# A change to a kernel

A Trainium2 kernel in Tile. Each change is traced through the code before it is run; then its result is given, and at the end why.

## The inputs

From the reference program:

~~~python
D_MODEL = 1024
BATCH = 1
SEQ = 256
DEPTH = 2
GRID_W = 64
CTX_LEN = 256
ROPE_THETA = 10000.0
NORM_EPS = 1e-6
SUBLN_EPS = 1e-5
LN_EPS = 1e-5
Q_BLOCK = 128
A_GROUPS = 8
A_WIDTH = D_MODEL // 2
A_GROUP_DIM = A_WIDTH // A_GROUPS
A_CHUNK = 128
B_HEADS = 4
B_HEAD_DIM = 64
B_V_DIM = 2 * B_HEAD_DIM
B_WIDTH = B_HEADS * B_V_DIM
B_QK = B_HEADS * 2 * B_HEAD_DIM
EVEN_IN = 3 * A_WIDTH + 2 * B_QK + 2 * B_WIDTH
EVEN_MIX = A_WIDTH + B_WIDTH
EVEN_SPLITS = (A_WIDTH, 2 * A_WIDTH, 3 * A_WIDTH, 3 * A_WIDTH + B_QK,
               3 * A_WIDTH + 2 * B_QK, 3 * A_WIDTH + 2 * B_QK + B_WIDTH)
C_HEADS = 8
C_NOPE = 128
C_ROPE = 64
C_V = 128
C_Q_RANK = 256
C_KV_RANK = 128
C_WIDTH = C_HEADS * C_V
ODD_IN = C_Q_RANK + C_KV_RANK + C_ROPE + C_WIDTH
ODD_SPLITS = (C_Q_RANK, C_Q_RANK + C_KV_RANK, C_Q_RANK + C_KV_RANK + C_ROPE)
N_EVEN = (DEPTH + 1) // 2
N_ODD = DEPTH // 2
F32 = jnp.float32
HEAD_DIM = 64
HEADS_A = 8
HEADS_B = 8
HEADS_C = 8
WIDTH = HEADS_A * HEAD_DIM
def setup_inputs(seed=0):
    out = dict(first_inputs(seed))
    for name, value in second_inputs(seed + 1).items():
        if name != "x":
            out[name + "_2"] = value
    return out
def setup_inputs(seed=0):
    import zlib
    import numpy as np
    out = dict(_drawn_inputs(seed))
    spreads = {}
    factors = {'norm_w': 8.0,
     'ada_b': 5.768,
     'a_bs': 8.0,
     'a_ln_w': 8.0,
     'a_ln_b': 8.0,
     'b_lq1': 8.0,
     'b_lk1': 4.053,
     'b_lq2': 189.136,
     'b_lk2': 8.0,
     'b_subln_w': 8.0,
     'c_q_norm_w': 8.0,
     'c_wq_b': 2.697,
     'c_kv_norm_w': 8.0,
     'final_w': 2.702,
     'norm_gain_2': 4.118,
     'forget_bias_2': 2.866}
    for name, (base, spread) in spreads.items():
        noise = np.random.default_rng([zlib.crc32(name.encode()), seed]).standard_normal(out[name].shape)
        drawn = base * np.exp(spread * noise) if base else spread * noise
        out[name] = __import__('jax').numpy.asarray(drawn.astype(out[name].dtype))
    for name, factor in factors.items():
        out[name] = (out[name] * factor).astype(out[name].dtype)
    return out
~~~

## The kernel

This version passes the check below. Parts that the changes do not touch are left out, as marked.

~~~python
import math
from collections import deque
from contextlib import ExitStack
import numpy as np
import concourse.bass as bass
import concourse.tile as tile
from concourse import mybir
from concourse._compat import with_exitstack
import concourse._compat as _compat
def _warn_once_fixed(msg, *args, **kwargs):
    kwargs.pop("level", None)
    pass
_compat.warn_once_per_call_stack = _warn_once_fixed
_compat.log.warn_once_per_call_stack = _warn_once_fixed
try:
    import concourse.bass as _b
    _b.log.warn_once_per_call_stack = _warn_once_fixed
except Exception:
    pass
FT = mybir.dt.float32
FR = mybir.dt.float32r
AF = mybir.ActivationFunctionType
OP = mybir.AluOpType
AX = mybir.AxisListType
D = 1024
S = 256
NT = S // 128
KD = D // 128
BIG = 1e30
LOW = -2e38
GONE = -3e38
TOPK = 64
def _units(w):
    k, n = w.shape
    return w.reshape(k // 256, 2, 128, n // 512, 512).transpose(3, 0, 2, 1, 4).reshape(n // 512, k // 256, 128, 1024)
def _unit1(w):
    k, n = w.shape
    return w.reshape(k // 256, 2, 128, n).transpose(0, 2, 1, 3).reshape(k // 256, 128, 2 * n)
def _fcol(v):
    return v.reshape(-1, 128).T
def _consts():
# ... lines 42 to 58 left out
    def tok(t):
        return t.reshape(NT, 128, -1).transpose(1, 0, 2).reshape(128, -1)
    big = np.concatenate([np.eye(128, dtype=f32), cmask, ctri, up, tok(cosl), tok(sinl), tok(cos2), tok(sin2)], axis=1)
    sel = np.tile(np.eye(2, dtype=f32), (2, 1))
    return big, sel
def _layout(i):
    i = {k: np.asarray(v) for k, v in i.items()}
    o = {}
    o["x"] = i["x"][0].reshape(NT, 128, D)
    o["ctx"] = i["ctx"][0].reshape(NT, 128, D)
    o["cc"] = np.stack([_fcol(i["c"][0]), _fcol(i["c_ctx"])], axis=2)
    o["cols"] = np.concatenate([_fcol(i["norm_w"][0]), _fcol(i["norm_w"][1]), _fcol(i["ada_b"][0]), _fcol(i["ada_b"][1]),
# ... lines 71 to 81 left out
    o["fb"] = i["forget_bias_2"]
    o["ew_out"] = _units(i["even_w_out"][0])
    ow = i["odd_w_in"][0]
    o["ow_in"] = _unit1(ow[:, :448])
    o["ow_z"] = _units(ow[:, 448:])
    wq = i["c_wq_b"][0].reshape(256, 8, 192)
    o["wq"] = _units(np.concatenate([wq[:, :, :128].reshape(256, 1024), wq[:, :, 128:].reshape(256, 512)], axis=1))
# ... lines 89 to 100 left out
def kernel_body(ctx: ExitStack, tc: tile.TileContext, A, out):
    nc = tc.nc
    v_, s_, g_, pe = nc.vector, nc.scalar, nc.gpsimd, nc.tensor
    def pool(name, bufs, space=None):
        kw = {"space": space} if space is not None else {}
        return ctx.enter_context(tc.tile_pool(name=name, bufs=bufs, **kw))
# ... lines 107 to 117 left out
    NHL = 12
    nbuf = {"t1": 6, "t2": 7, "t4": 4, "t8": 8, "a4": 2}
    def T(tag, shape, name="t", dt=FT):
        return (e8 if tag == "t8" else wk).tile(shape, dt, tag=tag, bufs=nbuf[tag], name=name)
    def bc(ap, shape):
        return ap.to_broadcast(shape)
    def tt(eng, o, a, b, op):
        eng.tensor_tensor(o, a, b, op=op)
    def split(src, shape, hi, lo):
        s_.copy(hi, src)
        tt(v_, lo, src, hi.bitcast(FT), OP.subtract)
    def load_unit(ap, n=1024, lo_eng=None, parts=2):
        raw = wp.tile([128, 1024], FT, tag="raw", bufs=4)
        nc.sync.dma_start(raw[:, :n], ap)
        out = []
        m = n // parts
        for c in range(parts):
            hi = wp.tile([128, 512], FR, tag="hi", bufs=NHL, name="hi")
            lo = wp.tile([128, 512], FR, tag="lo", bufs=NHL, name="lo")
            src = raw[:, c * m:(c + 1) * m]
            s_.copy(hi[:, :m], src)
            tt((lo_eng or (v_, v_))[c], lo[:, :m], src, hi[:, :m].bitcast(FT), OP.subtract)
            out.append((hi, lo))
        return out
# ... lines 142 to 144 left out
    AHEAD = 4
    def stage(loads, fn, r=None):
        main.append((loads, fn, r))
    def pump(n=None):
        if n is None:
# ... lines 150 to 162 left out
    def later(fn):
        deferred.append(fn)
    def flush():
        while deferred:
            deferred.pop(0)()
    def drain():
        flush()
        while bg:
            pump(1)
    def run_main(pre=()):
        pre = list(pre)
        for i, (loads, fn, r) in enumerate(main):
            units = pre + [ld() for ld in loads[len(pre):]]
            pre = [ld() for ld in main[i + 1][0][:AHEAD]] if i + 1 < len(main) else []
            if r is not None:
                rate[:2] = r if isinstance(r, tuple) else (r, 1)
            fn(units)
    def loads(ap, n=1024, g=0):
        e = [[(g_ if (2 * u + c) % 4 in ((), (1,), (1, 3), (1, 2, 3), (0, 1, 2, 3))[g] else v_) for c in range(2)]
             for u in range(ap.shape[0])]
        return [(lambda u=u: load_unit(ap[u], n, e[u])) for u in range(ap.shape[0])]
    def mm3(o, lh, ll, rh, rl, first, last):
        pe.matmul(o, lh, rh, start=first, stop=False)
        pe.matmul(o, lh, rl, start=False, stop=False)
        pe.matmul(o, ll, rh, start=False, stop=last)
    def pcopy(o, a, i):
        if i % 2:
            v_.tensor_copy(o, a)
        else:
            s_.copy(o, a)
    def proj_tok(units, n, xts, evac, c0=0, n1=None):
        n1 = n if n1 is None else n1
        for xh, xl, t0, t in xts:
            ps = pm.tile([128, 512], FT, tag="mm")
            o = ps[:, :n1 - c0]
            nk = 2 * len(units)
            for k in range(nk):
                hi, lo = units[k // 2][k % 2]
                mm3(o, xh[:, k, t0:t0 + 128], xl[:, k, t0:t0 + 128], hi[:, c0:n1], lo[:, c0:n1],
                    k == 0, k == nk - 1)
            flush()
            evac(t, o)
            pump()
    def proj_feat(units, xh, xl, evac, c=0):
        nk = 2 * len(units)
        for cb in range(4):
            ps = pm.tile([128, 512], FT, tag="mm")
            o = ps[:, :S]
            for k in range(nk):
                hi, lo = units[k // 2][k % 2]
                b = cb * 128
                mm3(o, hi[:, b:b + 128], lo[:, b:b + 128], xh[:, k, :], xl[:, k, :], k == 0, k == nk - 1)
            flush()
            evac(c * 4 + cb, o)
            pump()
    cs = cst.tile([128, 384 + 128 + 256 + 256 + 64], FT, name="cs")
    ident = cst.tile([128, 128], FT, name="ident")
    sel = cst.tile([4, 2], FT, name="sel")
    cols = cst.tile([128, 16 + 48 + 8], FT, name="cols")
    cc = cst.tile([128, 8, 2], FT, name="cc")
    nrm = cst.tile([128, 384], FT, name="nrm")
    lrow = T("t2", [128, 384], "lrow")
    ln = T("t4", [128, 1024], "ln")
    s_.dma_start(cc, A["cc"])
    s_.dma_start(ident, A["const"][:, 0:128])
    s_.dma_start(sel, A["sel"])
    s_.dma_start(cols, A["cols"])
    start_units = {}
    def ld0(j):
        start_units["a", j] = [load_unit(A["ada0"][j, u], lo_eng=((g_, g_), (v_, v_))[u]) for u in range(2)]
    def ldw(u):
        start_units["w", u] = load_unit(A["ew_in"][1, u])
    h = {nm: T("t8", [128, NT, D], "h_" + nm) for nm in ("x", "ctx")}
    nc.sync.dma_start(h["x"][:, 0, :], A["x"][0])
    ld0(0)
    for nm, t in (("x", 1), ("ctx", 0), ("ctx", 1)):
        nc.sync.dma_start(h[nm][:, t, :], A[nm][t])
    cmask = cs[:, 0:384]
    ctri = cs[:, 384:512]
    up = cs[:, 512:768]
    ones = cst.tile([128, 128], FR, name="ones")
    cosl = cs[:, 768:896].rearrange("p (t d) -> p t d", t=NT)
    sinl = cs[:, 896:1024].rearrange("p (t d) -> p t d", t=NT)
    cos2 = cs[:, 1024:1056].rearrange("p (t d) -> p t d", t=NT)
    sin2 = cs[:, 1056:1088].rearrange("p (t d) -> p t d", t=NT)
    ln_w, ln_b, subln = ln[:, 0:512], ln[:, 512:1024], lrow[:, 0:128]
    qnw, kvnw = nrm[:, 0:256], nrm[:, 256:384]
    mhalf = cst.tile([128, 8], FT, name="mhalf")
    v_.memset(mhalf, -0.5)
    def rsqrt_mean(ssq, n, width, eps):
        ms = sm.tile([128, 8], FT, tag="ms")
        v_.tensor_scalar(ms[:, :n], ssq, 1.0 / width, eps, op0=OP.mult, op1=OP.add)
        r = sm.tile([128, 8], FT, tag="rs")
        tt(g_, r[:, :n], ms[:, :n], mhalf[:, :n], OP.pow)
        return r
    def junk():
        return wk.tile([128, 512], mybir.dt.bfloat16, tag="junk", bufs=1, name="junk")
    def sumsq(src, n):
        ssq = sm.tile([128, 1], FT, tag="ssq")
        s_.activation(junk()[:, :n], src, AF.Square, accum_out=ssq)
        return ssq
    ssqs = {}
    def half_ssq(key, c, src):
        if c == 0:
            ssqs[key] = sm.tile([128, 2], FT, tag="ssqh", bufs=6, name="ssqh")
        s_.activation(junk()[:, :512], src, AF.Square, accum_out=ssqs[key][:, c:c + 1])
    def rsqrt_halves(q, eps):
        ms = sm.tile([128, 1], FT, tag="msh", name="msh")
        v_.tensor_scalar(ms, q[:, 0:1], q[:, 1:2], 1.0 / D, op0=OP.add, op1=OP.mult)
        v_.tensor_scalar(ms, ms, eps, None, op0=OP.add)
        r = sm.tile([128, 1], FT, tag="rsh", name="rsh")
        tt(g_, r, ms, mhalf[:, 0:1], OP.pow)
        return r
    ccs = cst.tile([128, 8, 2], FT, name="ccs")
    s_.activation(ccs, cc, AF.Tanh, scale=0.5)
    v_.scalar_tensor_tensor(ccs, ccs, 1.0, cc, op0=OP.add, op1=OP.mult)
    v_.tensor_scalar(ccs, ccs, 0.5, None, op0=OP.mult)
    c4 = cst.tile([128, 8, 4], FR, name="c4")
    v_.tensor_copy(c4[:, :, 0:2], ccs)
    tt(v_, c4[:, :, 2:4], ccs, c4[:, :, 0:2].bitcast(FT), OP.subtract)
    mod = [cst.tile([128, 8, 2, 2], FT, name=f"mod{l}") for l in range(2)]
    gate = [None, None]
    def mod_write(l, k, p2):
        m = mod[l][:, k]
        for i in range(2):
            b = 16 + 24 * l + 8 * i + k
            v_.tensor_scalar(m[:, i, :], p2[:, i, :], cols[:, b:b + 1], None, op0=OP.add)
        v_.tensor_scalar(m[:, 1, :], m[:, 1, :], 1.0, cols[:, l * 8 + k:l * 8 + k + 1], op0=OP.add, op1=OP.mult)
    def ada_block(j):
        units = start_units.pop(("a", j))
        ps = pT.tile([128, 512], FT, tag="pt", name="ps_ada")
        for k in range(8):
            hi, lo = units[k // 4][k // 2 % 2]
            b = (k % 2) * 256
            pe.matmul(ps[0:4, 0:256], c4[:, k, :], hi[:, b:b + 256], start=k == 0, stop=False)
            pe.matmul(ps[0:4, 0:256], c4[:, k, :], lo[:, b:b + 256], start=False, stop=k == 7)
        row = T("t2", [5, 512], "row")
        s_.copy(row[0:4, 0:256], ps[0:4, 0:256])
        p2 = pO.tile([128, 2, 2], FT, tag="o")
        for i in range(2):
            pe.matmul(p2[:, i, :], row[0:4, i * 128:(i + 1) * 128], sel, start=True, stop=True)
        mod_write(0, j, p2)
    gcol = [cst.tile([128, 8, 2 - l], FT, name=f"gcol{l}") for l in range(2)]
    GG = (0, 0, 0, 0, 0, 0, 0)
    R2 = (0, 0, 1, 0, 1.5, 1.5, 0, 2)
    ADA_P = lambda n: False
    def ada_sums():
        cb = []
        for q in range(2):
            c = T("a4", [128, D], "cb")
            g_.dma_start(c, A["crow"][q].partition_broadcast(128))
            th = T("t4", [128, D], "th")
            s_.activation(th, c, AF.Tanh, scale=0.5)
            v_.scalar_tensor_tensor(c, th, 1.0, c, op0=OP.add, op1=OP.mult)
            s_.mul(c, c, 0.5)
            cb.append(c)
        yield
        for n in range(32):
            l, i, k = (0, 2, n) if n < 8 else (1, n // 8 - 1, n % 8)
            w = wp.tile([128, 1024], FT, tag="raw", bufs=4, name="adaw")
            nc.sync.dma_start(w, A["adaT"][n])
            for q in range(2 - l if i == 2 else 2):
                dst = mod[l][:, k, i, q:q + 1] if i < 2 else gcol[l][:, k, q:q + 1]
                if ADA_P(n):
                    p = T("t4", [128, D], "adap")
                    tt(g_, p, w, cb[q], OP.mult)
                    s_.activation(p, p, AF.Copy, accum_out=dst)
                else:
                    j = wk.tile([128, D], mybir.dt.bfloat16, tag="t2", bufs=nbuf["t2"], name="adaj")
                    v_.tensor_tensor_reduce(j, w, cb[q], 1.0, 0.0, OP.mult, OP.add, dst)
            if k == 7:
                o = mod[l][:, :, i, :] if i < 2 else gcol[l]
                b = 16 + 24 * l + 8 * i
                tt(v_, o, o, bc(cols[:, b:b + 8, None], o.shape), OP.add)
                if i == 1:
                    v_.scalar_tensor_tensor(o, o, 1.0, bc(cols[:, l * 8:l * 8 + 8, None], o.shape), op0=OP.add, op1=OP.mult)
            yield
    def make_gate(l):
        gate[l] = T("t8", [128, 2 - l, D], f"gate{l}")
        for q in range(2 - l):
            for c in range(2):
                dg = T("t2", [128, 4, 128], "dg")
                tt(v_, dg, bc(ident[:, None, :], [128, 4, 128]),
                   bc(gcol[l][:, c * 4:(c + 1) * 4, q:q + 1], [128, 4, 128]), OP.mult)
                dh, dl = (T("t2", [128, 512], "dgs", FR) for _ in range(2))
                df = dg.rearrange("p a b -> p (a b)")
                s_.copy(dh, df)
                tt(v_, dl, df, dh.bitcast(FT), OP.subtract)
                p2 = pS.tile([128, 512], FT, tag="s", name="p2")
                pe.matmul(p2, ones, dh, start=True, stop=False)
                pe.matmul(p2, ones, dl, start=False, stop=True)
                pcopy(gate[l][:, q, c * 512:(c + 1) * 512], p2, c)
                yield
    def norm_rows(src):
        for c in range(2):
            half_ssq("in", c, src[:, c * 512:(c + 1) * 512])
        r = rsqrt_halves(ssqs.pop("in"), 1e-6)
        xs = T("t4", [128, D], "xs")
        v_.tensor_scalar(xs, src, r, None, op0=OP.mult)
        return xs
    def modulate(src, k, l, q, X, sl):
        n = sl.stop - sl.start
        a, b = mod[l][:, k, 1, q:q + 1], mod[l][:, k, 0, q:q + 1]
        f = T("t1", [128, 256], "f")
        v_.tensor_scalar(f[:, :n], src, a, b, op0=OP.mult, op1=OP.add)
        s_.copy(X[0][:, k, sl], f[:, :n])
        tt(v_, X[1][:, k, sl], f[:, :n], X[0][:, k, sl].bitcast(FT), OP.subtract)
    def x_pair(nm, main=True):
        if main:
            return [xp.tile([128, KD, S], FR, tag=f"x{i}", name=f"x{i}_{nm}") for i in range(2)]
        return [T("t8", [128, KD, S], f"x{i}_{nm}", FR) for i in range(2)]
    def transpose_rows(xs, c):
        ps = pT.tile([128, 4, 128], FT, tag="pt")
        for j in range(4):
            pe.transpose(ps[:, j, :], xs[:, c * 512 + j * 128:c * 512 + (j + 1) * 128], ident)
        return ps
    raw_x = T("t8", [128, KD, S], "raw_x")
    raw_c = [T("a4", [128, KD // 2, S], "raw_c") for _ in range(2)]
    raw_t = {"x": lambda j: raw_x[:, j, :], "ctx": lambda j: raw_c[j % 2][:, j // 2, :]}
    ld0(1)
    ldw(0)
    for nm in ("x", "ctx"):
        for t in range(NT):
            xs = norm_rows(h[nm][:, t, :])
            for c in range(2):
                ps = transpose_rows(xs, c)
                sl = slice(t * 128, (t + 1) * 128)
                if nm == "x":
                    pcopy(raw_x[:, c * 4:(c + 1) * 4, sl], ps, c)
                else:
                    for p in range(2):
                        pcopy(raw_c[p][:, c * 2:c * 2 + 2, sl], ps[:, p::2, :], c)
    XL, XC = x_pair("l"), x_pair("c", False)
    xt4 = [(XL[0], XL[1], 0, 0), (XL[0], XL[1], 128, 1), (XC[0], XC[1], 0, 2), (XC[0], XC[1], 128, 3)]
    vn = T("t8", [128, 4, 512], "vn")
    ug = T("t8", [128, 4, 512], "ug")
    def ev_v(t, ps):
        s1 = sm.tile([128, 1], FT, tag="s1")
        s_.activation(vn[:, t, :], ps, AF.Gelu, accum_out=s1)
        mu = sm.tile([128, 1], FT, tag="mu")
        v_.tensor_scalar(mu, s1, 1.0 / 512, None, op0=OP.mult)
        v_.tensor_scalar(vn[:, t, :], vn[:, t, :], mu, None, op0=OP.subtract)
        ssq = sumsq(vn[:, t, :], 512)
        r = rsqrt_mean(ssq, 1, 512, 1e-5)
        v_.scalar_tensor_tensor(vn[:, t, :], vn[:, t, :], r[:, 0:1], ln_w, op0=OP.mult, op1=OP.mult)
        tt(v_, vn[:, t, :], vn[:, t, :], ln_b, OP.add)
    ps4 = [pm.tile([128, 512], FT, tag="mm", name=f"ps{t}") for t in range(3)]
    ps4.append(pS.tile([128, 512], FT, tag="s", name="ps3"))
    SK = 2
    for j in range(KD + SK):
# ... lines 413 to 416 left out
        if j < KD:
            ada_block(j)
            for q, (nm, X) in enumerate((("x", XL), ("ctx", XC))):
                modulate(raw_t[nm](j), j, 0, q, X, slice(0, S))
        if j >= SK:
# ... lines 422 to 430 left out
    def first(units):
        for t in range(4):
            ev_v(t, ps4[t])
        bg2.append(ada_sums())
    stage([], first)
    def ev_u(t, ps):
        s_.activation(ug[:, t, :], ps, AF.Gelu)
    def tok(n, xts, evac, **kw):
        return lambda units: proj_tok(units, n, xts, evac, **kw)
    stage(loads(A["ew_in"][0], g=GG[0]), tok(512, xt4, ev_u), (1, R2[5]))
    lam = cst.tile([128, 4], FT, name="lam")
    sub4 = cst.tile([128, 128], FT, name="sub4")
    lam_init = 0.8 - 0.6 * math.exp(-0.3 * 0)
    def make_lam(units):
        lj = T("t1", [128, 2, 64], "lj")
        for m in range(2):
            b = 128 + 128 * m
            tt(v_, lj[:, m, :], lrow[:, b:b + 64], lrow[:, b + 64:b + 128], OP.mult)
        v_.tensor_reduce(lam[:, 0:2], lj, axis=AX.X, op=OP.add)
        s_.activation(lam[:, 0:2], lam[:, 0:2], AF.Exp)
        tt(v_, lam[:, 2:3], lam[:, 0:1], lam[:, 1:2], OP.subtract)
        v_.tensor_scalar(lam[:, 2:3], lam[:, 2:3], -1.0, -lam_init, op0=OP.mult, op1=OP.add)
        v_.tensor_scalar(sub4, subln, 0.5 * (1.0 - lam_init), None, op0=OP.mult)
    stage([], make_lam)
    def rope64(dst, src, t, nh):
        n = nh * 64
        tmp = T("t2", [128, 512], "ropet")
        tt(v_, dst.rearrange("p (h d) -> p h d", d=64), src.rearrange("p (h d) -> p h d", d=64),
           bc(cosl[:, t, None, :], [128, nh, 64]), OP.mult)
        s5 = src.rearrange("p (h g a j) -> p h g a j", g=2, a=2, j=16)
        t5 = tmp[:, :n].rearrange("p (h g a j) -> p h g a j", g=2, a=2, j=16)
        sn = sinl[:, t, :].rearrange("p (g a j) -> p g a j", g=2, a=2)
        for a in range(2):
            tt(v_, t5[:, :, :, a, :], s5[:, :, :, 1 - a, :], bc(sn[:, None, :, a, :], [128, nh, 2, 16]), OP.mult)
        tt(v_, dst, dst, tmp[:, :n], OP.add)
# ... lines 466 to 476 left out
            def post():
                p4 = transpose_rows(q, 0)
                sl = slice(t * 128, (t + 1) * 128)
                if sc is None:
                    s_.copy(dst[0][:, :, sl], p4)
                    tt(v_, dst[1][:, :, sl], p4, dst[0][:, :, sl].bitcast(FT), OP.subtract)
                else:
                    s_.mul(dst[:, :, sl], p4, sc)
            later(post)
        return f
    def ev_bv(t, ps):
        if t == 0:
            L0["V"] = T("t8", [128, 4, 512], "V")
        pcopy(L0["V"][:, t, :], ps, t)
    def after(fn, *pieces):
        def f(units):
            fn(units)
            for g, c in pieces:
                g(c)
        return f
    def mixing():
        ws = T("t4", [128, 8, 128], "ws")
        nc.sync.dma_start(ws, A["a_ws"])
        for g2 in range(4):
            ps = pO.tile([128, 2, 4, 64], FT, tag="o")
            for j in range(2):
                g = g2 * 2 + j
                pe.matmul(ps[:, j], ws[:, g, :], vn[:, :, g * 64:(g + 1) * 64], start=True, stop=True)
                u = ug[:, :, g * 64:(g + 1) * 64]
                v_.scalar_tensor_tensor(u, ps[:, j], cols[:, 64 + g:65 + g], u, op0=OP.add, op1=OP.mult)
            yield
    stage([], lambda units: bg.append(mixing()))
    stage(loads(A["ew_in"][4], g=GG[4]), tok(512, xt4, ev_qk("KT", None)))
    stage(loads(A["ew_in"][5], g=GG[5]), tok(512, xt4, ev_bv))
    def ev_bz(t, ps):
        if t == 0:
            L0["cat_b"] = T("t8", [128, 4, 512], "cat_b")
        z = L0["cat_b"][:, t, :]
        s_.activation(z, ps, AF.Tanh, scale=0.5)
        v_.scalar_tensor_tensor(z, z, 1.0, ps, op0=OP.add, op1=OP.mult)
    def diff_head(t, hd, o_ps, qs, rr):
        KT, V = L0["KT"], L0["V"]
# ... lines 519 to 521 left out
        rs = sm.tile([128, 2], FT, tag="rsum")
        for m in range(2):
            r = slice(64 * m, 64 * m + 64)
            s = pS.tile([128, 512], FT, tag="s")
            ks = slice(0, 512) if lat else slice(256, 512)
            mm3(s[:, :nk], qs[0][r, hd, :], qs[1][r, hd, :], KT[0][r, hd, ks], KT[1][r, hd, ks], True, True)
            mn = sm.tile([128, 1], FT, tag="mn")
# ... lines 529 to 532 left out
        w = sm.tile([128, 1], FT, tag="wdiff")
# ... lines 534 to 537 left out
        pt = pT.tile([128, 4, 128], FT, tag="pt")
# ... lines 539 to 546 left out
    def skew(gens):
        live = []
        gens = iter(gens)
        while True:
            g = next(gens, None)
            if g is not None:
                live.append(g)
            if not live:
                return
            for g in list(live):
                try:
                    next(g)
                except StopIteration:
                    live.remove(g)
            yield
    def diff_all():
        o_ps, qs, rr = {}, {}, {}
        def one(t, hd):
            if hd == 0:
# ... lines 566 to 569 left out
                o_ps[t] = pO.tile([128, 4, 128], FT, tag="o", name="o_ps")
                rr[t] = sm.tile([128, 4, 2], FT, tag="rr8", bufs=2, name="rr8")
# ... lines 572 to 575 left out
            ssq = sm.tile([128, 4], FT, tag="ssq4")
# ... lines 577 to 579 left out
            tt(v_, r[:, :4], r[:, :4], rr[t][:, :, 0], OP.mult)
            ob = T("t2", [128, 4, 128], "ob")
            for i in range(4):
                v_.scalar_tensor_tensor(ob[:, i, :], o[:, i, :], r[:, i:i + 1], sub4, op0=OP.mult, op1=OP.mult)
            z = L0["cat_b"][:, t, :]
            tt(v_, z, z, ob.rearrange("p h d -> p (h d)"), OP.mult)
        yield from skew(one(t, hd) for t in range(4) for hd in range(4))
    cat = {}
    def concat(c, t):
        nm = "x" if t < NT else "ctx"
        if nm not in cat:
            cat[nm] = x_pair("cat" + nm, t < NT)
        p4 = transpose_rows((ug if c == 0 else L0["cat_b"])[:, t, :], 0)
        sl = slice((t % NT) * 128, (t % NT) * 128 + 128)
        hi, lo = (X[:, c * 4:c * 4 + 4, sl] for X in cat[nm])
        s_.copy(hi, p4)
        tt(v_, lo, p4, hi.bitcast(FT), OP.subtract)
    def ev_az(t, ps):
        z = T("t2", [128, 512], "qtok")
        s_.activation(z, ps, AF.Tanh, scale=0.5)
        v_.scalar_tensor_tensor(z, z, 1.0, ps, op0=OP.add, op1=OP.mult)
        v_.scalar_tensor_tensor(ug[:, t, :], z, 0.5, ug[:, t, :], op0=OP.mult, op1=OP.mult)
        if t in (1, 2):
            for c in range(2):
                later(lambda c=c: concat(c, t - 1))
    def bq(units):
        drain()
        ev = ev_qk("QT", -(64 ** -0.5))
        def f(t, ps):
            ev(t, ps)
            if t == 1:
                bg.append(diff_all())
        proj_tok(units, 512, xt4, f)
    stage(loads(A["ew_in"][3], g=GG[3]), bq, (1, R2[4]))
    stage(loads(A["ew_in"][6], g=GG[6]), tok(512, xt4, ev_bz), (2, R2[0]))
    stage(loads(A["ew_in"][2], g=GG[2]), tok(512, xt4, ev_az), (2, R2[1]))
    def gated_res(l, c, then=None):
        def f(t, ps):
            nm, q = ("x", 0) if t < NT else ("ctx", 1)
            d = h[nm][:, t % NT, c * 512:(c + 1) * 512]
            tmp = T("t2", [128, 512], "res")
            tt(v_, tmp, ps, gate[l][:, q, c * 512:(c + 1) * 512], OP.mult)
            tt(v_, d, d, tmp, OP.add)
            if l == 0 or t < NT:
                half_ssq((nm, t % NT), c, d)
            if l == 1:
                if c == 0 and t == 0:
                    B2["fin"] = row_gain(0)
                    B2["h"] = T("t8", [128, NT, D], "hx")
                hw = B2["h"][:, t, c * 512:(c + 1) * 512]
                tt(v_, hw, d, B2["fin"][:, c * 512:(c + 1) * 512], OP.mult)
                half_ssq(("w", t), c, hw)
            if then is not None:
                then(t)
        return f
    X1, B2 = {}, {}
    def row_gain(i):
        gt = T("t4", [128, D], "gain")
        g_.dma_start(gt, A["rows2"][i].partition_broadcast(128))
        return gt
    def norm1(t):
        nm, q = ("x", 0) if t < NT else ("ctx", 1)
        if t % NT == 0:
            X1[nm] = x_pair("1" + nm, q == 0)
        X = X1[nm]
        r = rsqrt_halves(ssqs.pop((nm, t % NT)), 1e-6)
        xs = T("t4", [128, D], "xs")
        sl = slice((t % NT) * 128, (t % NT + 1) * 128)
        for c in range(2):
            cl = slice(c * 512, (c + 1) * 512)
            v_.tensor_scalar(xs[:, cl], h[nm][:, t % NT, cl], r, None, op0=OP.mult)
        def post():
            for c in range(2):
                ps = transpose_rows(xs, c)
                f = T("t2", [128, 4, 128], "f4")
                for j in range(4):
                    k = c * 4 + j
                    s_.activation(f[:, j, :], ps[:, j, :], AF.Identity, bias=mod[1][:, k, 0, q:q + 1],
                                  scale=mod[1][:, k, 1, q:q + 1])
                hi, lo = X[0][:, c * 4:c * 4 + 4, sl], X[1][:, c * 4:c * 4 + 4, sl]
                v_.tensor_copy(hi, f)
                tt(v_, lo, f, hi.bitcast(FT), OP.subtract)
        later(post)
    def xts2(nm):
        X, t = cat[nm], 0 if nm == "x" else NT
        return [(X[0], X[1], 0, t), (X[0], X[1], 128, t + 1)]
    def reload(nm):
        h[nm] = T("t8", [128, NT, D], "h2_" + nm)
        nc.sync.dma_start(h[nm], A[nm].rearrange("t p d -> p t d"))
    def even_out(units):
        reload("x")
        g = make_gate(0)
        later(lambda: next(g))
        bg.append(g)
        proj_tok(units, 512, xts2("x"), gated_res(0, 0))
        drain()
        reload("ctx")
        for c in range(2):
            for t in (2, 3):
                concat(c, t)
        proj_tok(units, 512, xts2("ctx"), gated_res(0, 0))
    stage(loads(A["ew_out"][0]), even_out, (2, R2[2]))
    stage(loads(A["ew_out"][1]), lambda units: proj_tok(units, 512, xts2("ctx") + xts2("x"), gated_res(0, 1, norm1)),
          (1, R2[3]))
    O1 = {}
    def ev_in(t, ps):
        if t == NT:
            ckq = T("t8", [128, 4, 512], "ckq", FR)
            O1["cq"] = [ckq[:, i, :].rearrange("p (k t) -> p k t", k=2) for i in range(2)]
            O1["ck"] = [ckq[:, 2 + i, :].rearrange("p (k t) -> p k t", k=4) for i in range(2)]
            ckv = T("t8", [128, 4, 512], "ckv", FR)
            O1["kr"] = [ckv[:, i, :].rearrange("p (k t) -> p k t", k=4) for i in range(2)]
            O1["cv"] = [ckv[:, 2 + i, :].rearrange("p (k t) -> p k t", k=4) for i in range(2)]
        cqT, ckT, krT, cv = O1["cq"], O1["ck"], O1["kr"], O1["cv"]
        o = 256 if t < NT else 0
        kt = t + 2 if t < NT else t - 2
        n = T("t2", [128, 448], "cqn")
        ssq = sm.tile([128, 2], FT, tag="ssq2")
        s_.activation(junk()[:, :128], ps[:, o:o + 128], AF.Square, accum_out=ssq[:, 1:2])
        if t < NT:
            s_.activation(junk()[:, :256], ps[:, 0:256], AF.Square, accum_out=ssq[:, 0:1])
            r = rsqrt_mean(ssq[:, 0:1], 1, 256, 1e-6)
            v_.scalar_tensor_tensor(n[:, 0:256], ps[:, 0:256], r[:, 0:1], qnw, op0=OP.mult, op1=OP.mult)
        r = rsqrt_mean(ssq[:, 1:2], 1, 128, 1e-6)
        v_.scalar_tensor_tensor(n[:, 256:384], ps[:, o:o + 128], r[:, 0:1], kvnw, op0=OP.mult, op1=OP.mult)
        s_.copy(cv[0][:, kt, :], n[:, 256:384])
        tt(v_, cv[1][:, kt, :], n[:, 256:384], cv[0][:, kt, :].bitcast(FT), OP.subtract)
        kr = T("t1", [128, 128], "kr")
        if t < NT:
            rope64(kr[:, 0:64], ps[:, 384:448], t, 1)
        else:
            v_.tensor_copy(kr[:, 0:64], ps[:, 128:192])
        v_.tensor_copy(kr[:, 64:128], kr[:, 0:64])
        def post():
            pt = pT.tile([128, 4, 128], FT, tag="pt")
            if t < NT:
                for i in range(2):
                    pe.transpose(pt[:, i, :], n[:, i * 128:(i + 1) * 128], ident)
            pe.transpose(pt[:, 2, :], n[:, 256:384], ident)
            pe.transpose(pt[:, 3, :], kr, ident)
            if t < NT:
                sl = slice(t * 128, (t + 1) * 128)
                s_.copy(cqT[0][:, :, sl], pt[:, 0:2, :])
                tt(v_, cqT[1][:, :, sl], pt[:, 0:2, :], cqT[0][:, :, sl].bitcast(FT), OP.subtract)
            s_.copy(ckT[0][:, kt, :], pt[:, 2, :])
            tt(v_, ckT[1][:, kt, :], pt[:, 2, :], ckT[0][:, kt, :].bitcast(FT), OP.subtract)
            s_.copy(krT[0][:, kt, :], pt[:, 3, :])
            tt(v_, krT[1][:, kt, :], pt[:, 3, :], krT[0][:, kt, :].bitcast(FT), OP.subtract)
        later(post)
    def odd_in(units):
        XL, XC = X1["x"], X1["ctx"]
        proj_tok(units, 448, [(XC[0], XC[1], 0, 2), (XC[0], XC[1], 128, 3)], ev_in, c0=256)
        proj_tok(units, 448, [(XL[0], XL[1], 0, 0), (XL[0], XL[1], 128, 1)], ev_in)
    def ev_silu_t(dst):
        def f(cb, ps):
            s_.activation(dst[:, cb, :], ps, AF.Tanh, scale=0.5)
            v_.scalar_tensor_tensor(dst[:, cb, :], dst[:, cb, :], 1.0, ps, op0=OP.add, op1=OP.mult)
        return f
    def odd_z(c):
        def f(units):
            if c == 0:
                O1["z"] = T("t8", [128, 8, S], "zT")
            proj_feat(units, X1["x"][0], X1["x"][1], ev_silu_t(O1["z"]), c)
        return f
    def ev_qr(t, ps):
        if t == 0:
            O1["qr"] = T("t8", [128, 8, S], "qr", FR)
        q = T("t2", [128, 512], "qtok")
        rope64(q, ps, t, 8)
        q2 = T("t4", [128, 8, 2, 64], "q2", FR)
        q3 = q.rearrange("p (h d) -> p h d", d=64)
        s_.mul(q2[:, :, 0, :], q3, -sc1)
        v_.scalar_tensor_tensor(q2[:, :, 1, :], q3, -sc1, q2[:, :, 0, :].bitcast(FT), op0=OP.mult, op1=OP.subtract)
        def post():
            qs = q2.rearrange("p h a d -> p (h a d)").bitcast(FT)
            for c in range(2):
                pcopy(O1["qr"][:, c * 4:c * 4 + 4, t * 128:(t + 1) * 128], transpose_rows(qs, c), c)
        later(post)
    def odd_qr(units):
        c = O1["cq"]
        proj_tok(units, 512, [(c[0], c[1], 0, 0), (c[0], c[1], 128, 1)], ev_qr)
    def hl(tag, src, name):
        t = T(tag, [128, 2, S], name, FR)
        s_.copy(t[:, 0, :], src)
        tt(v_, t[:, 1, :], src, t[:, 0, :].bitcast(FT), OP.subtract)
        return t
    def odd_qn(c):
        def f(units):
            if c == 0:
                O1["qp"] = [T("t8", [128, 8, S], f"qp{i}", FR) for i in range(2)]
            wk_hi, wk_lo = units[1][0]
            def ev(cb, ps):
                qn = hl("t2", ps, "qn")
                def post():
                    b = slice(cb % 4 * 128, cb % 4 * 128 + 128)
                    p = pm.tile([128, 512], FT, tag="mm", name="qp")
                    mm3(p[:, :S], wk_hi[:, b], wk_lo[:, b], qn[:, 0, :], qn[:, 1, :], True, True)
                    qh, ql = (x[:, cb, :] for x in O1["qp"])
                    s_.mul(qh, p[:, :S], -sc1)
                    v_.scalar_tensor_tensor(ql, p[:, :S], -sc1, qh.bitcast(FT), op0=OP.mult, op1=OP.subtract)
                later(post)
            proj_feat(units[:1], O1["cq"][0], O1["cq"][1], ev, c)
            if c == 1:
                flush()
        return f
    sc1 = (128 + 64) ** -0.5
    def mla_head(hd):
        qp, qr = O1["qp"], O1["qr"]
        kr0, kr1, c0, c1 = (c.rearrange("p k t -> p (k t)") for c in O1["kr"] + O1["ck"])
        cv, zT = O1["cv"], O1["z"]
        es = []
        for t in range(NT):
            sl = slice(t * 128, (t + 1) * 128)
            s = (pS if t == 0 else pm).tile([128, 512], FT, tag="s" if t == 0 else "mm", name="s")
            pe.matmul(s, qr[:, hd, sl], kr0, start=True, stop=False)
            pe.matmul(s, qr[:, hd, sl], kr1, start=False, stop=False)
            mm3(s, qp[0][:, hd, sl], qp[1][:, hd, sl], c0, c1, False, True)
            mx = sm.tile([128, 1], FT, tag="mn")
            v_.tensor_reduce(mx, s, axis=AX.X, op=OP.min)
            e = T("t2", [128, 512], "a")
            rs = sm.tile([128, 2], FT, tag="rsum")
            s_.activation(e, s, AF.Exp, bias=mx, scale=-1.0, accum_out=rs[:, 0:1])
            rr = sm.tile([128, 2], FT, tag="rr")
            v_.reciprocal(rr[:, 0:1], rs[:, 0:1])
            s_.mul(e, e, rr[:, 0:1])
            es.append(e)
        yield
        ph, pl = (T("t4", [128, 4, S], "pt_sb", FR) for _ in range(2))
        for t in range(NT):
            sl = slice(t * 128, (t + 1) * 128)
            pt = transpose_rows(es[t], 0)
            s_.copy(ph[:, :, sl], pt)
            tt(v_, pl[:, :, sl], pt, ph[:, :, sl].bitcast(FT), OP.subtract)
        yield
        o = pO.tile([128, S], FT, tag="o")
        for kt in range(4):
            mm3(o, cv[0][:, kt, :], cv[1][:, kt, :], ph[:, kt, :], pl[:, kt, :], kt == 0, kt == 3)
        oc = hl("t2", o, "oc")
        yield
        if hd == 0:
            O1["o"] = x_pair("o1")
        OT = O1["o"]
        wh, wl = O1["wv"][hd // 4][0]
        b = slice(hd % 4 * 128, (hd % 4 + 1) * 128)
        ov = pm.tile([128, 512], FT, tag="mm", name="ov")[:, :S]
        mm3(ov, wh[:, b], wl[:, b], oc[:, 0, :], oc[:, 1, :], True, True)
        f = T("t1", [128, 256], "f")
        v_.scalar_tensor_tensor(f, ov, 0.5, zT[:, hd, :], op0=OP.mult, op1=OP.mult)
        s_.copy(OT[0][:, hd, :], f)
        tt(v_, OT[1][:, hd, :], f, OT[0][:, hd, :].bitcast(FT), OP.subtract)
    def mla_go(units):
        O1["wv"] = units
        bg.append(skew(mla_head(hd) for hd in range(8)))
    stage(loads(A["ow_in"], 896), odd_in, (0, R2[6]))
    stage(loads(A["ow_z"][0]), odd_z(0), (0, R2[7]))
    stage(loads(A["wq"][2]), odd_qr)
    for c in range(2):
        stage([lambda c=c: load_unit(A["wq"][c, 0]), lambda c=c: load_unit(A["wk"][c], 512, parts=1)], odd_qn(c))
    stage([lambda c=c: load_unit(A["wv"][c], 512, parts=1) for c in range(2)], mla_go)
    stage(loads(A["ow_z"][1]), after(odd_z(1), (lambda l: [*make_gate(l)], 1)), 1)
    stage([], lambda units: drain())
    def norm2(l, t, r=None):
        if t == 0:
            B2["X"] = x_pair("b2")
        X = B2["X"]
        if r is None:
            r = rsqrt_halves(ssqs.pop(("h", t)), 1e-6)
        xs = T("t4", [128, D], "xs")
        sl = slice(t * 128, (t + 1) * 128)
        for c in range(2):
            cl = slice(c * 512, (c + 1) * 512)
            v_.scalar_tensor_tensor(xs[:, cl], B2["h"][:, t, cl], r, B2["gain"][:, cl], op0=OP.mult, op1=OP.mult)
        def post():
            for c in range(2):
                ps = transpose_rows(xs, c)
                hi, lo = X[0][:, c * 4:c * 4 + 4, sl], X[1][:, c * 4:c * 4 + 4, sl]
                s_.copy(hi, ps)
                tt(v_, lo, ps, hi.bitcast(FT), OP.subtract)
        later(post)
    def between(t):
        if t == 0:
            B2["gain"] = row_gain(1)
        r = rsqrt_halves(ssqs.pop(("x", t)), 1e-6)
        q = ssqs.pop(("w", t))
        m = sm.tile([128, 2], FT, tag="mb", name="mb")
        v_.tensor_scalar(m[:, 0:1], q[:, 0:1], q[:, 1:2], 1.0 / D, op0=OP.add, op1=OP.mult)
        v_.tensor_scalar(m[:, 1:2], r, r, m[:, 0:1], op0=OP.mult, op1=OP.mult)
        v_.tensor_scalar(m[:, 1:2], m[:, 1:2], 1e-6, None, op0=OP.add)
        r2 = sm.tile([128, 2], FT, tag="r2b", name="r2b")
        tt(g_, r2[:, 0:1], m[:, 1:2], mhalf[:, 0:1], OP.pow)
        tt(v_, r2[:, 1:2], r2[:, 0:1], r, OP.mult)
        norm2(0, t, r2[:, 1:2])
        s_.mul(B2["h"][:, t, :], B2["h"][:, t, :], r)
    def odd_out(c, then=None):
        def f(units):
            OT = O1["o"]
            proj_tok(units, 512, [(OT[0], OT[1], 0, 0), (OT[0], OT[1], 128, 1)], gated_res(1, c, then))
        return f
    stage(loads(A["ow_out"][0]), odd_out(0))
    stage(loads(A["ow_out"][1]), odd_out(1, between))
    def rope16(dst, src, t, nh):
        s3 = src.rearrange("p (h d) -> p h d", d=64)
        d3 = dst.rearrange("p (h d) -> p h d", d=64)
        ab = T("t1", [128, 2, 8, 16], "rab")
        a, b = ab[:, 0], ab[:, 1]
        tt(v_, a[:, :nh], s3[:, :, 0:16], bc(cos2[:, t, None, :], [128, nh, 16]), OP.mult)
        for i in range(2):
            tt(v_, b[:, :nh, 8 * i:8 * i + 8], s3[:, :, 8 - 8 * i:16 - 8 * i],
               bc(sin2[:, t, None, 8 * i:8 * i + 8], [128, nh, 8]), OP.mult)
        tt(v_, d3[:, :, 0:16], a[:, :nh], b[:, :nh], OP.add)
    kbd = []
    RATE = (3, 1, 1)
    def layer2(l):
        Y = {}
        def xts():
            X = B2["X"]
            return [(X[0], X[1], 0, 0), (X[0], X[1], 128, 1)]
        def w2(c, fn, r=None):
            stage(loads(A["w2"][l, c]), fn, r)
        def toks(n, evac):
            return lambda units: proj_tok(units, n, xts(), evac)
        def feats(evac, c=0):
            return lambda units: proj_feat(units, B2["X"][0], B2["X"][1], evac, c)
        def ev_rope(get):
            def f(t, ps):
                dst = get(t)[:, t, :]
                s_.copy(dst, ps)
                rope16(dst, ps, t, 8)
            return f
        def q_split(src, sc):
            q = T("t2", [128, 2, S], "qs", FR)
            s_.mul(q[:, 0, :], src, sc)
            v_.scalar_tensor_tensor(q[:, 1, :], src, sc, q[:, 0, :].bitcast(FT), op0=OP.mult, op1=OP.subtract)
            return q
        def k_split(src, i):
            kb = kbd[i]
            for hh in range(2):
                r = slice(64 * hh, 64 * hh + 64)
                k2 = src[r].rearrange("p (k c) -> p k c", k=2)
                s_.copy(kb[r, 0, :, hh, :], k2)
                tt(v_, kb[r, 1, :, hh, :], k2, kb[r, 0, :, hh, :].bitcast(FT), OP.subtract)
            return kb
        def pair_scores(q, kb):
            s0 = pS.tile([128, 512], FT, tag="s", name="s0")
            k0, k1 = (kb[:, i].rearrange("p k h c -> p (k h c)") for i in range(2))
            mm3(s0[:, 0:256], q[:, 0, 0:128], q[:, 1, 0:128], k0[:, 0:256], k1[:, 0:256], True, True)
            s1 = pS.tile([128, 512], FT, tag="s", name="s1")
            mm3(s1, q[:, 0, 128:256], q[:, 1, 128:256], k0, k1, True, True)
            s1 = s1.rearrange("p (k h c) -> p k h c", k=2, h=2)
            return lambda hh: (s0[:, hh * 128:hh * 128 + 128], s1[:, :, hh, :])
        def hviews(x):
            return x[:, 0:128], x[:, 128:384].rearrange("p (k c) -> p k c", k=2)
        def get_qi(t):
            if t == 0:
                Y["qi"] = T("t4", [128, NT, 512], "qi")
            return Y["qi"]
        w2(12, toks(512, ev_rope(get_qi)), 0)
        def ev_misc(t, ps):
            if t == 0:
                dsa = T("a4", [128, 1024], "dsa")
                Y["isc"], Y["dbias"], Y["kiT"] = dsa[:, 0:384], dsa[:, 384:768], dsa[:, 768:1024]
                Y["wi"] = sm.tile([128, NT, 8], FT, tag="wi", bufs=1, name="wi")
                Y["fl"] = sm.tile([128, NT, 8], FT, tag="fl", bufs=1, name="fl")
                Y["fb"] = sm.tile([128, 8], FT, tag="fb", bufs=1, name="fb")
# ... lines 944 to 950 left out
            pt = pT.tile([128, 4, 128], FT, tag="pt")
            pe.transpose(pt[:, 0, :], k, ident)
            v_.tensor_copy(Y["kiT"][:, t * 128:(t + 1) * 128], pt[:, 0, :])
        def misc(units):
            xh, xl = B2["X"]
            ps = pm.tile([128, 512], FT, tag="mm")
# ... lines 957 to 962 left out
            pt = pT.tile([128, 4, 128], FT, tag="pt")
# ... lines 964 to 968 left out
            bg.append(fox_sum())
        stage(loads(A["w2m"][l], 160), misc, 0)
        def fox_sum():
            fl = Y["fl"]
            def t16(tag):
                return sm.tile([128, NT, 8], FT, tag=tag, bufs=1, name=tag)
# ... lines 975 to 990 left out
            cps = pO.tile([8, S], FT, tag="o")
# ... lines 992 to 995 left out
            Y["cd"] = dr.tile([8, S], FT, tag="cd", name="cd")
            g_.dma_start(Y["cd"], cT)
            yield
        def fox_bias(hd):
            b = T("t1", [128, 384], "fbias")
            cd = Y["cd"]
            g_.dma_start(b[:, 0:128], cd[hd, 0:128].partition_broadcast(128))
            g_.dma_start(b[:, 128:384], cd[hd].partition_broadcast(128))
            for c in (0, 256):
                tt(g_, b[:, c:c + 128], b[:, c:c + 128], cmask[:, 0:128], OP.add)
            return b
        def select():
# ... lines 1008 to 1010 left out
            def one(pr):
                pt = pT.tile([128, 4, 128], FT, tag="pt")
# ... lines 1013 to 1031 left out
            for _ in range(TOPK // 8):
                for t, sl in halves:
                    m8 = sm.tile([128, 8], FT, tag="m8")
# ... lines 1035 to 1040 left out
        def attention(n):
            QK, V, gT, O = Y["QK", n], Y["V", n], Y["gT", n], Y["O", n]
            def one(pr):
                bias = [cmask if n == 0 else Y["dbias"] if n == 1 else fox_bias(pr * 2 + hh) for hh in range(2)]
                if n < 2:
                    pt = pT.tile([128, 4, 128], FT, tag="pt")
# ... lines 1047 to 1055 left out
                for hh in range(2):
                    e = T("t2", [128, 512], "a")[:, 0:384]
                    mn = sm.tile([128, 2], FT, tag="mn2")
                    rs = sm.tile([128, 2], FT, tag="rsum")
# ... lines 1060 to 1064 left out
                    rr = sm.tile([128, 2], FT, tag="rr")
# ... lines 1066 to 1071 left out
                for hh in range(2):
                    pt = pT.tile([128, 4, 128], FT, tag="pt")
# ... lines 1074 to 1079 left out
                o = pO.tile([128, S], FT, tag="o", name="o")
# ... lines 1081 to 1090 left out
        for n in range(3):
            def get(i, n=n):
                def f(t):
                    if t == 0 and i == 0:
                        Y["QK", n] = T("t8", [128, 2, NT, 512], "QK")
                    return Y["QK", n][:, i]
                return f
            def ev_c(i, n=n):
                def f(cb, ps):
                    if cb == 0 and i == 0:
                        Y["QK", n] = T("t8", [128, 2, 4, S], "QK")
                    pcopy(Y["QK", n][:, i, cb, :], ps, cb + i)
                return f
            def ev_v2(t, ps, n=n):
                if t == 0:
                    VG = T("t8", [128, 8, S], "VG")
                    Y["V", n] = VG[:, 0:4, :].rearrange("p a b -> p (a b)").rearrange("p (t n) -> p t n", t=NT)
                    Y["gT", n] = VG[:, 4:8, :]
                pcopy(Y["V", n][:, t, :], ps, t)
            def ev_g2(cb, ps, n=n):
                ev_silu_t(Y["gT", n])(cb, ps)
            def start_attn(units, n=n):
                O2 = T("t8", [128, 8, S], "O2", FR)
                Y["O", n] = [O2[:, 0:4, :], O2[:, 4:8, :]]
                bg.append(attention(n))
# ... lines 1116 to 1118 left out
            w2(4 * n + 3, feats(ev_g2))
            stage([], start_attn)
        for n in range(3):
            for c in range(2):
                def merge(units, n=n, c=c):
                    if c == 0:
                        Y["tm", n] = T("t8", [128, 8, S], "tm")
                    tm = Y["tm", n]
                    proj_feat(units, B2["X"][0], B2["X"][1],
                              lambda cb, ps: s_.activation(tm[:, cb, :], ps, AF.Tanh, scale=0.5), c)
                w2(13 + 2 * n + c, merge, 1)
            def ev_y(cb, ps, n=n):
# ... lines 1131 to 1142 left out
                if n == 2:
                    M = Y["M"]
                    s_.copy(M[0][:, cb, :], mg[:, cb, :])
                    tt(v_, M[1][:, cb, :], mg[:, cb, :], M[0][:, cb, :].bitcast(FT), OP.subtract)
            for c in range(2):
                def branch(units, n=n, c=c):
                    if n == 2:
                        drain()
                    O = Y["O", n]
                    proj_feat(units, O[0], O[1], lambda cb, ps: ev_y(cb, ps, n), c)
                stage(loads(A["wb"][l, n, c]), branch)
        def res(c):
            def f(t, ps):
                d = B2["h"][:, t, c * 512:(c + 1) * 512]
                if c == 0 and t == 0:
                    B2["gain" if l == 0 else "fin"] = row_gain(2 if l == 0 else 3)
                v_.scalar_tensor_tensor(d, ps, 0.25, d, op0=OP.mult, op1=OP.add)
                half_ssq(("h", t), c, d)
                if c == 1 and l == 0:
                    norm2(1, t)
                if c == 1 and l == 1:
                    last(t)
            return f
        for c in range(2):
            def fin(units, c=c):
                M = Y["M"]
                proj_tok(units, 512, [(M[0], M[1], 0, 0), (M[0], M[1], 128, 1)], res(c))
            stage(loads(A["wo2"][l, c]), fin)
    def last(t):
        r = rsqrt_halves(ssqs.pop(("h", t)), 1e-6)
        y = T("t4", [128, D], "y")
        for c in range(2):
            cl = slice(c * 512, (c + 1) * 512)
            v_.scalar_tensor_tensor(y[:, cl], B2["h"][:, t, cl], r, B2["fin"][:, cl], op0=OP.mult, op1=OP.mult)
            nc.sync.dma_start(out[t * 128:(t + 1) * 128, cl], y[:, cl])
    def mk_kbd(units):
        for i in range(2):
            kb = T("a4", [128, 2, 2, 2, 128], "kbd", FR) if i == 0 else cst.tile([128, 2, 2, 2, 128], FR, name="kbd1")
            z = T("t2", [128, 512], "zero")
            g_.memset(z, 0.0)
            for c in range(2):
                v_.tensor_copy(kb[:, c].rearrange("p k h c -> p (k h c)"), z)
            kbd.append(kb)
# ... lines 1186 to 1189 left out
def kernel(**inputs):
# ... lines 1191 to 1196 left out
    for name, a in _layout(inputs).items():
        arrays[f"in_{name}_dram"] = a
        aps[name] = nc.dram_tensor(f"in_{name}_dram", a.shape, _mybir.dt.from_np(a.dtype), kind="ExternalInput").ap()
    out = nc.dram_tensor("out_0_dram", (S, D), _mybir.dt.from_np(np.dtype("float32")), kind="ExternalOutput").ap()
# ... lines 1201 to 1205 left out
~~~

## The check

Each version is built for the chip and then run in the instruction-level simulator with its race detector on. The run must end, and the outputs must be finite and agree with the reference within bounds. A version can fail by a data race, a semaphore race, a deadlock, NaN or inf, wrong values, a read of memory that it has not written, or a refusal by the build. The simulator fills memory that was never written with NaN and refuses most reads of bytes that still belong to an earlier tile. Tile gives a tile its slot at its first write; tiles of one tag take their slots in the order in which the code first writes them, while other ready work may be reordered; a deadlock over slots is found when the kernel is built.

## Change 1, to the kernel above

~~~diff
--- before.py
+++ after.py
@@ -304,7 +304,7 @@
         mod_write(0, j, p2)
     gcol = [cst.tile([128, 8, 2 - l], FT, name=f"gcol{l}") for l in range(2)]
     GG = (0, 0, 0, 0, 0, 0, 0)
-    R2 = (0, 0, 1, 0, 1.5, 1.5, 0, 2)
+    R2 = (0, 0, 1, 0, 1.5, 1.5, 0, 0)
     ADA_P = lambda n: False
     def ada_sums():
         cb = []
~~~

### Trace

1. Diff, one hunk: the last entry of `R2` goes from 2 to 0. `R2[7]` is used once, in `stage(loads(A["ow_z"][0]), odd_z(0), (0, R2[7]))`. No shape, tag or bank changes. What changes is how far background work advances by program order; the buffers behind it are `mod[1]` and `gcol[l]`.

2. Where the number goes. `run_main` does `rate[:2] = r if isinstance(r, tuple) else (r, 1)`, so this stage sets `rate[:2]` to (0, 0) in place of (0, 2). The body of `pump` is left out. From the printed uses, the first number paces `bg` and the second paces `bg2`, whose only printed entry is `bg2.append(ada_sums())`. A stage with `r=None` keeps the previous rate, so the zero also reaches the `wq[2]`, two `odd_qn` and `mla_go` stages.

3. Demand on `ada_sums`. It yields once after building `cb`, then once per n from 0 to 31. From `l, i, k = (0, 2, n) if n < 8 else (1, n // 8 - 1, n % 8)`: n = 0..7 write `gcol[0]`, 8..15 write shifts in `mod[1]`, 16..23 write scales there, and 24..31 write `gcol[1][:, 0..7, 0:1]`. The bias add `tt(v_, o, o, bc(cols...))` for a group runs only at k = 7. So `gcol[1]` is complete after 1 + 32 = 33 advances.

4. Supply before the changed stage, at one `pump()` per projection block:
 - `ew_in[0]` at 1.5, four blocks: 6.
 - `ew_in[4]`, rate kept: 12.
 - `ew_in[5]`: 18.
 - `bq` at `R2[4]` = 1.5: 24.
 - `ew_in[6]` and `ew_in[2]` at 0: 24.
 - `even_out` at `R2[2]` = 1, two x and two ctx blocks: 28.
 - `ew_out[1]` and `odd_in` at 0: 28.
 
5. Are the earlier consumers still served? `make_gate(0)` needs 9 advances and 24 are done. `norm1` reads `mod[1]` in `ew_out[1]`; it needs n = 23, that is 25 advances, and 28 are done. Both come before the changed stage, so they close.

6. Supply from the changed stage on. Before the change, `odd_z(0)` has four pumps at 2, 28 + 8 = 36, which covers 33. After it, four pumps at 0 leave 28. `odd_qr` has two pumps and the `odd_qn` stages four each, all at 0. `mla_go` has none. The next stage is `stage(loads(A["ow_z"][1]), after(odd_z(1), (lambda l: [*make_gate(l)], 1)), 1)`; the plain 1 sets `rate[:2]` to (1, 1), and `proj_feat` pumps four times: 32. That is `cb` plus n = 0..30.

7. Does `make_gate(1)` then read something unwritten? `after` runs `fn(units)` and then exhausts `make_gate(1)` at once. At c = 1 it reads `gcol[l][:, c * 4:(c + 1) * 4, q:q + 1]`, k = 4..7. Column k = 7 is written only by n = 31, which is not yet emitted. Tile orders accesses by the code's order, so the later write becomes a write after this read and cannot feed it. The group's bias add is missing too. No line in `make_gate` checks or advances `bg2`.

8. Could another call supply the missing advance? `drain` calls `pump(1)` while `bg` is non-empty, and `even_out` drains with `diff_all` and `make_gate(0)` possibly pending. Whether `pump(1)` also moves `bg2` is in the left-out body. The printed `if n is None:` separates rate-paced calls from explicit ones, which suggests that it does not, but one extra advance would meet 33. This stays open. The drain after `ow_z[1]` is too late either way.

9. What follows from the read. `gcol` comes from `cst.tile` and column 7 has had no writer, so the stated NaN fill is read. `dg` takes ident times NaN over block j = 3, and zeros of `ident` do not remove NaN. `split`-style copies put it into `dh` and `dl`; `pe.matmul(p2, ones, dh...)` spreads it to every partition of gate columns 896..1023. `gated_res(1, 1)` multiplies it into `h["x"]` and on to the output.

10. Other hazards: no wait order, PSUM tag or slot count is altered beyond moving `ada_sums` pieces later. Their `raw` tiles are written and used within one step, so no slot cycle shows on that tag.

11. Forecast: 32 advances against 33 leave one `gcol[1]` column unwritten when `make_gate(1)` reads it, and NaN turns up. A direct refusal as an unwritten read is the nearby alternative; the unseen `pump` body is the main chance of a pass.

Verdict before the run: it produces NaN or inf (chance of passing: 22 in 100).

### Result

The version read memory that it had not written, or went out of bounds.

~~~text
RuntimeError: Attempt to read data for sbuf tensor gcol1_138 (id: 33) accessed memory that's partially uninitialized
~~~

## Trying a fix

Step 7 already found this fault, on the counts of step 6: `gcol1_138` in the message is `gcol[1]`, read partially uninitialized by `make_gate(1)`. A repair must finish `ada_sums` before that read; doing so at the call depends on no pump rate and keeps `R2[7]` at 0.

~~~diff
--- before.py
+++ after.py
@@ -837,5 +837,5 @@
         stage([lambda c=c: load_unit(A["wq"][c, 0]), lambda c=c: load_unit(A["wk"][c], 512, parts=1)], odd_qn(c))
     stage([lambda c=c: load_unit(A["wv"][c], 512, parts=1) for c in range(2)], mla_go)
-    stage(loads(A["ow_z"][1]), after(odd_z(1), (lambda l: [*make_gate(l)], 1)), 1)
+    stage(loads(A["ow_z"][1]), after(odd_z(1), (lambda q: [[*g] for g in q], bg2), (lambda l: [*make_gate(l)], 1)), 1)
     stage([], lambda units: drain())
     def norm2(l, t, r=None):
~~~

Whatever remains in `bg2` is emitted after the last projection block and before `make_gate(1)`, so all eight columns and the bias add come first. The next stage has no loads, so no prefetched `raw` tile waits there. One risk is the left-out `pump`, which later meets an exhausted generator and likely handles its end as usual. Another is the later release of the `a4` tiles in `cb`, but their later users come in later stages. Both risks look small. Chance of passing: 88 in 100.

The patched version passed the check.

The pass confirms that finishing `bg2` before `make_gate(1)` cures the fault; the patched version was not run on a chip. It does not test the count of 32. `R2[7]` stays 0. Given up is the chance to spread the last pieces over projection blocks. By the trace's count a rate of (1, 2) on the `ow_z[1]` stage gives 28 + 8 = 36 advances and could mend it too; that was not tried. The forecast guessed at `pump` and at where `mk_kbd` is staged, both left out.

## Why change 1 failed

The deciding rule comes from the code: every piece of `ada_sums` must be emitted before `make_gate(1)`, since Tile orders accesses as the code writes them. Before the change `R2[7]` = 2 protected the gate, with 28 + 8 = 36 advances by the end of `odd_z(0)` on the trace's count, which leaves out any advance by the drains. A chip (not run) would be harmed: the gate takes at least one column that holds whatever bytes lay there, and all eight lack the bias.

The trace in hindsight. The trace had the cause right, but its forecast named NaN in the output, while the checker refused the read itself. Steps 4, 6 and 7 decided it.

Step 11 is off in "NaN turns up": the run stopped with a RuntimeError at the read, so the spread that step 9 follows into `p2` and `h["x"]` was never reached. Step 9 is off for the same reason where it says that the NaN fill is read. The trace named the refused read only as a "nearby alternative".

Steps 2 and 8 rested on the left-out body of `pump`. The result settles step 8's doubt: whatever the drains advanced, part of `gcol[1]` was still unwritten. Step 7 also named the missing bias add; the patched version lacks that fault, since it exhausts `ada_sums` before the gate.

To carry over. When a pacing constant for background pieces is lowered, count the advances up to each consumer that does not drain them, and compare with the pieces up to the last one that writes its operand. If a VectorE input such as `gcol[1]` has never been written, this checker stops at the read, before any NaN can spread.
